# A change to a kernel

A Trainium2 kernel in raw Bass. Each change is traced through the code before it is run; then its result is given, and at the end why.

## The inputs

From the reference program:

~~~python
D_MODEL = 2048
BATCH = 1
SEQ = 256
DEPTH = 1
CHUNK = 64
SSM_EXPAND = 2
D_INNER = SSM_EXPAND * D_MODEL
SSM_HEAD_DIM = 64
SSM_HEADS = D_INNER // SSM_HEAD_DIM
SSM_GROUPS = 8
SSM_STATE = 128
CONV_K = 4
CONV_DIM = D_INNER + 2 * SSM_GROUPS * SSM_STATE
ATT_HEAD_DIM = 64
ATT_HEADS = D_MODEL // ATT_HEAD_DIM
ATT_KV_HEADS = 8
WINDOW = 128
WINDOW_CHUNKS = WINDOW // CHUNK
REL_BUCKETS = 32
REL_MAX_DIST = 128
D_FF = 4 * D_MODEL
EPS = 1e-6
Z_OFF = 0
XBC_OFF = Z_OFF + D_INNER
DT_OFF = XBC_OFF + CONV_DIM
Q_OFF = DT_OFF + SSM_HEADS
K_OFF = Q_OFF + ATT_HEADS * ATT_HEAD_DIM
V_OFF = K_OFF + ATT_KV_HEADS * ATT_HEAD_DIM
GA_OFF = V_OFF + ATT_KV_HEADS * ATT_HEAD_DIM
GB_OFF = GA_OFF + D_MODEL
IN_COLS = GB_OFF + D_MODEL
kernel_name = 'hybrid_ssd_swa_sink_encoder'
_drawn_inputs = setup_inputs
def setup_inputs(seed: int = 0) -> dict:
    key = jax.random.key(seed)
    ks = jax.random.split(key, 20)
    f32 = jnp.float32
    def nrm(k, shape, fan_in):
        return jax.random.normal(k, shape, f32) * (fan_in ** -0.5)
    x = jax.random.normal(ks[0], (BATCH, SEQ, D_MODEL), f32)
    rel_table = jax.random.normal(ks[1], (REL_BUCKETS, ATT_HEADS), f32) * 0.5
    norm1_w = 1.0 + 0.05 * jax.random.normal(ks[2], (DEPTH, D_MODEL), f32)
    w_in = nrm(ks[3], (DEPTH, D_MODEL, IN_COLS), D_MODEL)
    conv_w = nrm(ks[4], (DEPTH, CONV_K, CONV_DIM), CONV_K)
    conv_b = 0.02 * jax.random.normal(ks[5], (DEPTH, CONV_DIM), f32)
    dt0 = jnp.exp(jax.random.uniform(ks[6], (DEPTH, SSM_HEADS), f32,
                                     math.log(1e-3), math.log(1e-1)))
    dt_bias = dt0 + jnp.log(-jnp.expm1(-dt0))
    a_log = jnp.log(jax.random.uniform(ks[7], (DEPTH, SSM_HEADS), f32, 1.0, 16.0))
    d_skip = 1.0 + 0.05 * jax.random.normal(ks[8], (DEPTH, SSM_HEADS), f32)
    ssm_norm_w = 1.0 + 0.05 * jax.random.normal(ks[9], (DEPTH, D_INNER), f32)
    sinks = 0.5 * jax.random.normal(ks[10], (DEPTH, ATT_HEADS), f32)
    w_proj_ssm = nrm(ks[11], (DEPTH, D_INNER, D_MODEL), D_INNER)
    w_proj_attn = nrm(ks[12], (DEPTH, ATT_HEADS * ATT_HEAD_DIM, D_MODEL), ATT_HEADS * ATT_HEAD_DIM)
    w_out = nrm(ks[13], (DEPTH, D_MODEL, D_MODEL), D_MODEL)
    norm2_w = 1.0 + 0.05 * jax.random.normal(ks[14], (DEPTH, D_MODEL), f32)
    w_up = nrm(ks[15], (DEPTH, D_MODEL, D_FF), D_MODEL)
    w_down = nrm(ks[16], (DEPTH, D_FF, D_MODEL), D_FF)
    final_norm_w = 1.0 + 0.05 * jax.random.normal(ks[17], (D_MODEL,), f32)
    return {'x': x, 'rel_table': rel_table, 'norm1_w': norm1_w, 'w_in': w_in,
            'conv_w': conv_w, 'conv_b': conv_b, 'dt_bias': dt_bias, 'a_log': a_log,
            'd_skip': d_skip, 'ssm_norm_w': ssm_norm_w, 'sinks': sinks,
            'w_proj_ssm': w_proj_ssm, 'w_proj_attn': w_proj_attn, 'w_out': w_out,
            'norm2_w': norm2_w, 'w_up': w_up, 'w_down': w_down,
            'final_norm_w': final_norm_w}
def setup_inputs(seed=0):
    import zlib
    import numpy as np
    out = dict(_drawn_inputs(seed))
    spreads = {}
    factors = {'conv_b': 4.045, 'd_skip': 9.565, 'sinks': 8.0}
    for name, (base, spread) in spreads.items():
        noise = np.random.default_rng([zlib.crc32(name.encode()), seed]).standard_normal(out[name].shape)
        drawn = base * np.exp(spread * noise) if base else spread * noise
        out[name] = jnp.asarray(drawn.astype(out[name].dtype))
    for name, factor in factors.items():
        out[name] = (out[name] * factor).astype(out[name].dtype)
    return out
~~~

## The kernel

This version passes the check below. Parts that the changes do not touch are left out, as marked.

~~~python
from contextlib import ExitStack
import numpy as np
import concourse.bass as bass
from concourse import mybir
F32 = mybir.dt.float32
F32R = mybir.dt.float32r
ALU = mybir.AluOpType
ACT = mybir.ActivationFunctionType
AX = mybir.AxisListType
P = 128
T = 256
TB = T // P
D = 2048
DI = 4096
L = 64
NCH = T // L
SSM_H, SSM_G, NST = 64, 8, 128
HPG = SSM_H // SSM_G
ATT_H, KV, HD = 32, 8, 64
WIN = 2 * L
BUCKETS, MAX_DIST = 32, 128
DFF = 8192
EPS = 1e-6
# ... lines 24 to 32 left out
IN_COLS = GB_OFF + D
CW = 512
KT = D // P
KPU = 2
# ... lines 37 to 42 stand in the diff
C_CONVB = C_CONVW + 4 * CONV_T
C_N1 = C_CONVB + CONV_T
C_N2 = C_N1 + KT
C_SSMN = C_N2 + KT
# ... lines 47 to 53 left out
SW = 3 * P
K_ONES = K_MASK + SW
K_ALL = K_ONES + P
LINE = 192
class Lin:
    def __init__(self, c, terms=()):
        self.c, self.terms = c, tuple(terms)
    def __add__(self, k):
        return Lin(self.c + k, self.terms)
    def along(self, coef, reg):
        return Lin(self.c, self.terms + ((coef, reg),))
    def over(self, d):
        assert all(k % d == 0 for k, _ in self.terms)
        return Lin(self.c // d, [(k // d, r) for k, r in self.terms])
    def times(self, m):
        return Lin(self.c * m, [(k * m, r) for k, r in self.terms])
    def mod(self, d):
        assert all(k % d == 0 for k, _ in self.terms)
        return self.c % d
    def val(self):
        v = self.c
        for k, r in self.terms:
            v = r * k + v
        return v
def at(base, step, i):
    return Lin(base + step * i) if isinstance(i, int) else Lin(base).along(step, i)
def cut_at_off(i, size, off):
    return slice(off + i * size, off + (i + 1) * size) if isinstance(i, int) else bass.ds(i * size + off, size)
def cut_at(i, size):
    return slice(i * size, (i + 1) * size) if isinstance(i, int) else bass.ds(i * size, size)
class Chunk:
    def __init__(self, unit, units, number):
        self.unit = unit
        self.units = units
        self.end = unit + units
        self.bank = number.mod(2)
        self.turn = number.over(2)
        self.left = self.turn + 1
DT_UNITS = 2
# ... lines 93 to 98 left out
U_OUT = U_MERGE + 4 * MERGE_U - 2 * UPC
U_MLP = U_OUT + 4 * UPC
HALF_U = 8 * UPC + 4 * 2 * UPC
N_BC, N_Q, N_X, N_MERGE, N_OUT, N_MLP, HALF_N = 2, 6, 10, 28, 42, 46, 12
# ... lines 103 to 113 left out
def gb_chunk(j):
    return Chunk(at(U_MERGE - UPC, MERGE_U, j), UPC, at(N_MERGE - 1, 4, j))
def ssm_chunk(j):
    return Chunk(at(U_MERGE, MERGE_U, j), 2 * UPC, at(N_MERGE, 4, j))
def att_chunk(j):
    return Chunk(at(U_MERGE + 2 * UPC, MERGE_U, j), UPC, at(N_MERGE + 1, 4, j))
# ... lines 120 to 127 left out
def joined(a, b):
    return {u: a.get(u, []) + b.get(u, []) for u in sorted({*a, *b})}
def next_ga(j):
    return Chunk(at(U_MERGE + 3 * UPC, MERGE_U, j), UPC, at(N_MERGE + 2, 4, j))
def next_gb(j):
    return Chunk(at(U_MERGE + 4 * UPC, MERGE_U, j), UPC, at(N_MERGE + 3, 4, j))
# ... lines 134 to 146 stand in the diff
    ctx = ExitStack()
    with ctx:
        def sb(name, shape, dt=F32, stack=ctx):
            return stack.enter_context(nc.sbuf_tensor(name, shape, dt))
        def sem(name):
            return ctx.enter_context(nc.semaphore(name))
# ... lines 153 to 166 stand in the diff
        kdup = sb("kdup", [P, KV, L + T], stack=mix)
        v_win = sb("v_win", [P, NCH, CW], stack=mix)
        bias_g = sb("bias_g", [P, 4, WIN], stack=mix)
        cbm = sb("cbm", [P, SSM_G, SW], stack=mix)
# ... lines 171 to 181 left out
        cb_g = sb("cb_g", [P, SW], stack=mix)
        smx = sb("smx", [P, 5, 8], stack=mix)
        mix.close()
# ... lines 185 to 190 stand in the diff
        zs = xc
        sq = xdt[:, :, :].rearrange("p b (j t) -> p (b j) t", t=T)
        ms_g, rstd_g = sq[:, 2, :], sq[:, 3, :]
        mrg = ExitStack()
        y_lo = sb("y_lo", [P, 32, T], F32R, stack=mrg)
        att_lo = sb("att_lo", [P, KT, T], F32R, stack=mrg)
        sga = sb("sga", [P, TB, CW], stack=mrg)
        sgb = sb("sgb", [P, TB, CW], stack=mrg)
        y_hi = sb("y_hi", [P, 32, T], F32R, stack=mrg)
# ... lines 200 to 211 stand in the diff
        acc = [ctx.enter_context(nc.psum_tensor(f"acc{n}", [P, 2, 512], F32)) for n in range(2)]
        mp = ctx.enter_context(nc.psum_tensor("mp", [P, 4, 512], F32))
# ... lines 214 to 223 stand in the diff
        line_done, line_copied, skew_stored = sem("line_done"), sem("line_copied"), sem("skew_stored")
        pads_ready, kv_copied, kv_spread = sem("pads_ready"), sem("kv_copied"), sem("kv_spread")
        q_copied = sem("q_copied")
        xraw_ready, conv_step, conv_done, silu_done = sem("xraw_ready"), sem("conv_step"), sem("conv_done"), sem("silu_done")
        cb_done, cbm_ready = sem("cb_done"), sem("cbm_ready")
# ... lines 229 to 233 left out
        xT_done, xdt_ready, y_done, z_ready = sem("xT_done"), sem("xdt_ready"), sem("y_done"), sem("z_ready")
        gate_step, gated, squared, sumsq_done = sem("gate_step"), sem("gated"), sem("squared"), sem("sumsq_done")
        cb_step, fold_step, folded = sem("cb_step"), sem("fold_step"), sem("folded")
        gn_step, ms_ready, gn_ln, rstd0_ready, y_out = sem("gn_step"), sem("ms_ready"), sem("gn_ln"), sem("rstd0_ready"), sem("y_out")
        y_hi_done, y_lo_done, att_lo_done = sem("y_hi_done"), sem("y_lo_done"), sem("att_lo_done")
# ... lines 239 to 254 stand in the diff
                    sp.wait_ge(lo_ready, (n + (1 - RING)).val())
                sp.dma_start(raw[:, slot, :].rearrange("p (k c) -> p k c", k=src.shape[1]), src).then_inc(loaded[slot], 16)
            def chunk(ch, w, col, row0=0):
                for u in range(ch.units):
                    r = row0 + u * KPU * P
                    rows = w[r:r + KPU * P] if isinstance(r, int) else w[bass.ds(r, KPU * P)]
                    src = rows[:, col:col + CW] if isinstance(col, int) else rows[:, bass.ds(col, CW)]
# ... lines 262 to 286 left out
            with sp.Fori(0, 2) as half:
                with sp.Fori(0, 4) as pair:
                    for j in range(2):
# ... lines 290 to 299 stand in the diff
            pool.memset(v_win[0:L, 0, :], 0.0).then_inc(pads_ready, 1)
            pool.memset(xraw[:, :, 0:3], 0.0).then_inc(pads_ready, 1)
            def group_qkv(g):
                pool.tensor_copy(q_g[:, :, :], qatt[:, cut_at(g, 2), :]).then_inc(qkv_ready, 1)
                pool.tensor_copy(k_g[:, :], kdup[:, cut_at(g, 1), :].rearrange("p a t -> p (a t)")).then_inc(qkv_ready, 1)
# ... lines 305 to 323 left out
                group_qkv(g + 1)
            group(SSM_G - 1)
            for p in range(4):
# ... lines 327 to 332 stand in the diff
                for u in range(count):
                    for hook in (hooks or {}).get(u, ()):
                        hook()
                    m = n + u
                    slot = m.mod(RING)
                    act.wait_ge(loaded[slot], (m.over(RING) + 1).times(16).val())
                    if m.c >= RING:
                        act.wait_ge(unit_used, (m + (1 - RING)).val())
                    act.activation(w_hi[:, slot, :], raw[:, slot, :], ACT.Copy).then_inc(hi_ready, 1)
            def wait_full(ch):
# ... lines 343 to 374 stand in the diff
                act.wait_ge(line_copied, 1)
                src = bass.AP(line_sb.tensor, line_sb.offset, [list(line_sb.ap[0]), [0, L], [1, LINE]])
# ... lines 377 to 383 stand in the diff
                act.wait_ge(dt_step, 2)
                act.activation(dtw[:, 2, :], dtw[:, 1, :], ACT.Exp).then_inc(dt_act, 1)
            def dt_ln():
# ... lines 387 to 393 left out
            def load_decays(g):
                for n in range(2):
                    for half in range(2):
                        first = g * HPG + 4 * n
                        src = decay_rows[half, first:first + 4] if isinstance(first, int) else decay_rows[half, bass.ds(first, 4)]
                        src = bass.AP(src.tensor, src.offset, [[0, L], [SW, 4], [1, SW]])
                        act.dma_start(dec[n][half * L:(half + 1) * L, :, :], src).then_inc(dec_loaded, 16)
            def load_bias(g):
                for half in range(2):
                    src = bias_skew[g * 4:g * 4 + 4] if isinstance(g, int) else bias_skew[bass.ds(g * 4, 4)]
# ... lines 404 to 502 left out
            def gate(ch, dst):
                wait_full(ch)
                act.activation(dst, acc[ch.bank][:, :, :], ACT.Sigmoid).then_inc(chunk_free[ch.bank], 1)
            def cut_y(part):
# ... lines 507 to 513 left out
                else:
                    dst, src = att_hi[:, cut_at(part - 8, 4), :], qatt[:, cut_at(part - 8, 4), :]
# ... lines 516 to 522 left out
            def merge_gates(j, last):
                cut_chunk(ssm_chunk(j), {3: [lambda: gate(gb_chunk(j), sgb[:, :, :])]})
                cut_chunk(att_chunk(j))
                if not last:
                    cut_chunk(next_ga(j))
                    def gate_a():
                        act.wait_ge(chunk_free[0], ssm_chunk(j).left.val())
                        gate(next_ga(j), sga[:, :, :])
                    def sgb_used():
                        act.wait_ge(mg_done, at(2, 2, j).val())
# ... lines 533 to 554 stand in the diff
                    tiles = bass.ds(pair * 8 + 4 * j, 4)
                def relu_():
                    wait_full(ch)
                    act.activation(relu[:, :, :], banks(ch), ACT.Relu).then_inc(chunk_free[ch.bank], 1)
                    act.wait_ge(chunk_free[ch.bank], ch.left.val())
                def square_():
                    act.activation(relu2[:, :, :], relu[:, :, :], ACT.Square).then_inc(relu_sq, 1)
                    act.wait_ge(relu_sq, (q + 1).val())
                def hi_():
                    act.activation(hT_hi[:, tiles, :], relu2[:, :, :], ACT.Copy).then_inc(hT_hi_done, 1)
# ... lines 565 to 581 stand in the diff
                for u in range(count):
                    for hook in (hooks or {}).get(u, ()):
                        hook()
                    m = n + u
                    slot = m.mod(RING)
                    dve.wait_ge(hi_ready, (m + 1).val())
                    dve.tensor_tensor(w_lo[:, slot, :], raw[:, slot, :], w_hi[:, slot, :], ALU.subtract).then_inc(lo_ready, 1)
            def wait_full(ch):
# ... lines 590 to 624 stand in the diff
            def dt_a():
                dve.wait_ge(dt_act, 2)
                v = dtw[:, 0, :]
# ... lines 628 to 765 left out
                def gate():
                    dve.wait_ge(chunk_free[1], z.left.val())
                    dve.wait_ge(gate_step, at(4, 4, g).val())
                    dve.tensor_tensor(yg, yg, zs[:, :, :], ALU.mult).then_inc(gated, 1)
# ... lines 770 to 807 left out
            def merge(j, last):
                ssm, att = ssm_chunk(j), att_chunk(j)
                def mcols(b):
                    return merged[:, b, cut_at(j, CW)]
                def ssm_part():
# ... lines 813 to 816 left out
                def att_part():
                    wait_full(att)
                    dve.wait_ge(chunk_free[1], att.turn.val())
                    for b in range(TB):
                        dve.tensor_tensor(sgb[:, b, :], acc[1][:, b, :], sgb[:, b, :], ALU.mult).then_inc(mg_step if b == 0 else chunk_free[1], 1)
                    dve.wait_ge(chunk_free[0], ssm.left.val())
# ... lines 823 to 855 stand in the diff
                    tiles = bass.ds(pair * 8 + 4 * j, 4)
                def run():
# ... lines 858 to 878 stand in the diff
                if ch.turn.c > 0:
                    pe.wait_ge(chunk_free[ch.bank], ch.turn.val())
            def token_major(ch, hi, lo, hooks=None):
                nk = ch.units * KPU
                start_chunk(ch)
                for u in range(ch.units):
# ... lines 885 to 887 left out
                    slot = m.mod(RING)
                    pe.wait_ge(lo_ready, (m + 1).val())
                    for kk in range(KPU):
                        k = u * KPU + kk
                        wh, wl = (w[:, slot, kk * CW:(kk + 1) * CW] for w in (w_hi, w_lo))
                        for b in range(TB):
                            bs = slice(b * P, (b + 1) * P)
                            o = acc[ch.bank][:, b, :]
                            pe.matmul(o, hi[:, k, bs], wh, start=(k == 0), stop=False)
# ... lines 897 to 903 stand in the diff
                        hook()
                    m = ch.unit + u
                    slot = m.mod(RING)
                    pe.wait_ge(lo_ready, (m + 1).val())
                    for kk in range(KPU):
                        k = u * KPU + kk
# ... lines 910 to 938 stand in the diff
                mm.then_inc(unit_used, 1)
            pe.wait_ge(table_loaded, 32)
            pe.matmul(mp[0:ATT_H, 3, 0:LINE], relt_sb, onehot_sb, start=True, stop=True).then_inc(line_done, 1)
            feature_major(K_CHUNK)
            def dt_transposes():
                pe.wait_ge(dt_ready, 1)
                for n, tile in enumerate((8, 9)):
                    for blk in range(TB):
# ... lines 947 to 952 stand in the diff
                feature_major(bc_chunk(j))
            feature_major(q_chunk(0))
            def cb_products(groups):
                def run():
                    pe.wait_ge(silu_done, 4)
                    pe.wait_ge(tmcols_ready, 1)
                    pe.wait_ge(line_copied, 1)
                    for g in groups:
                        if g >= 4:
                            pe.wait_ge(cbm_ready, g - 3)
                        b_, c_ = bc[:, g, :], bc[:, SSM_G + g, :]
                        pe.matmul(mp[:, g % 4, 0:T], b_[:, 0:P], c_, start=True, stop=True)
                        pe.matmul(mp[:, g % 4, T:SW], b_[:, P:T], c_[:, P:T], start=True, stop=True).then_inc(cb_done, 1)
# ... lines 966 to 971 left out
            def group(g):
# ... lines 973 to 1009 left out
                def weighted_values():
                    pe.wait_ge(pT_copied, (it + 1).val())
                    for c in range(NCH):
                        for e in range(2):
                            o = mp[e * HD:(e + 1) * HD, 0, :].rearrange("p (t q) -> p t q", t=2)[:, :, c * L:(c + 1) * L]
                            pt = probsT[:, e, :].rearrange("p (b t q) -> p b t q", b=2, t=2)[:, c // 2, :, (c % 2) * L:(c % 2 + 1) * L]
                            mm = pe.matmul(o, v_g[:, c, :], pt, start=True, stop=True)
# ... lines 1017 to 1025 left out
            feature_major(z_chunk(0), part(group(0), 0))
            with pe.Fori(0, SSM_G - 1) as g:
                feature_major(next_x(g), part(group(g), UPC))
                feature_major(next_z(g), joined(part(group(g), 2 * UPC), part(group(g + 1), 0)))
# ... lines 1030 to 1036 stand in the diff
                    token_major(next_ga(j), st_hi, st_lo)
                    token_major(next_gb(j), st_hi, st_lo)
# ... lines 1039 to 1057 stand in the diff
    nb = BUCKETS // 2
    ret = (rel > 0).astype(np.int32) * nb
    n = np.abs(rel)
    exact = nb // 2
# ... lines 1062 to 1064 left out
def kernel(x, rel_table, norm1_w, w_in, conv_w, conv_b, dt_bias, a_log, d_skip, ssm_norm_w, sinks,
# ... lines 1066 to 1075 left out
    cols = np.concatenate([
# ... lines 1077 to 1081 left out
    consts = np.concatenate([np.eye(P, dtype=np.float32), tri, one, tri, one], axis=1)
# ... lines 1083 to 1101 left out
~~~

## The check

Each version is built for the chip and then run in the instruction-level simulator with its race detector on. The run must end, and the outputs must be finite and agree with the reference within bounds. A version can fail by a data race, a semaphore race, a deadlock, NaN or inf, wrong values, a read of memory that it has not written, or a refusal by the build. The simulator fills memory that was never written with NaN and refuses most reads of bytes that still belong to an earlier tile.

## Change 1, to the kernel above

~~~diff
--- before.py
+++ after.py
@@ -37,6 +37,7 @@
 UPC = KT // KPU
 RING = 4
 UE = KPU * CW
+MAIN, LAST = (slice(0, 3 * CW // 2), slice(3 * CW // 2, 3 * CW)), slice(3 * CW, D)
 MASKED = -1.0e30
 CONV_T = CONV_DIM // P
 C_CONVW = 0
@@ -134,13 +135,13 @@
 def out_chunk(j):
     return Chunk(Lin(U_OUT + j * UPC), UPC, Lin(N_OUT + j))
 def up_chunk(half, j, pair=None):
-    unit = Lin(U_MLP + j * UPC).along(HALF_U, half)
-    number = Lin(N_MLP + j).along(HALF_N, half)
+    unit = at(U_MLP + j * UPC, HALF_U, half)
+    number = at(N_MLP + j, HALF_N, half)
     if pair is not None:
         unit, number = unit.along(2 * UPC, pair), number.along(2, pair)
     return Chunk(unit, UPC, number)
 def down_chunk(half, j):
-    return Chunk(Lin(U_MLP + (8 + 2 * j) * UPC).along(HALF_U, half), 2 * UPC, Lin(N_MLP + 8 + j).along(HALF_N, half))
+    return Chunk(at(U_MLP + (8 + 2 * j) * UPC, HALF_U, half), 2 * UPC, at(N_MLP + 8 + j, HALF_N, half))
 def build(nc, x, w_in, w_ssm, w_att, w_out, w_up, w_down, rel_table, fnorm, cols_in, consts_in, onehot_in, out):
     decay_rows = nc.dram_tensor("decay_rows", (2, SSM_H, SW), F32).ap()
     bias_skew = nc.dram_tensor("bias_skew", (ATT_H, L, LINE), F32).ap()
@@ -153,14 +154,17 @@
         raw = sb("raw", [P, RING, UE])
         w_hi = sb("w_hi", [P, RING, UE], F32R)
         w_lo = sb("w_lo", [P, RING, UE], F32R)
-        st_hi = sb("st_hi", [P, KT, T], F32R)
-        st_lo = sb("st_lo", [P, KT, T], F32R)
         cols = sb("cols", [P, C_ALL])
         consts = sb("consts", [P, K_ALL])
-        stat = sb("stat", [P, 16])
+        stat = sb("stat", [P, 24])
+        sums = stat[:, 0:8].rearrange("p (b n) -> p b n", b=TB)
+        ms, root, rstd_1, newton, rstd, rstd_sq = (stat[:, n:n + TB] for n in range(8, 20, 2))
         ident = consts[:, K_ID:K_ID + P]
         mask = consts[:, K_MASK:K_MASK + SW]
         ones = consts[:, K_ONES:K_ONES + P]
+        front = ExitStack()
+        st_hi = sb("st_hi", [P, KT, T], F32R, stack=front)
+        st_lo = sb("st_lo", [P, KT, T], F32R, stack=front)
         mix = ExitStack()
         y32 = sb("y32", [P, 32, T], stack=mix)
         qatt = sb("qatt", [P, KT, T], stack=mix)
@@ -185,6 +189,8 @@
         x_tm = y32[:, 0:16, :].rearrange("p (b j) t -> p b (j t)", b=TB)
         bc = y32[:, 0:16, :]
         dtw = y32[0:SSM_H, 16:32, :]
+        unread_x = y32[:, 16:20, :].rearrange("p j t -> p (j t)")
+        diag = y32[:, 20, :].rearrange("p (b t) -> p b t", b=TB)
         line_sb = y32[0:ATT_H, 31, 0:LINE]
         relt_sb = y32[0:BUCKETS, 30, 0:ATT_H]
         onehot_sb = y32[0:BUCKETS, 30, ATT_H:ATT_H + LINE]
@@ -200,12 +206,15 @@
         att_hi = sb("att_hi", [P, KT, T], F32R, stack=mrg)
         merged = sb("merged", [P, TB, D], stack=mrg)
         mrg.close()
+        front.close()
         mlp = ExitStack()
-        h_tm = sb("h_tm", [P, TB, D], stack=mlp)
-        u2 = sb("u2", [P, TB, D], stack=mlp)
         relu = sb("relu", [P, 4, T], stack=mlp)
         relu2 = sb("relu2", [P, 4, T], stack=mlp)
         fw = sb("fw", [P, D], stack=mlp)
+        out_sb = sb("out_sb", [P, TB, D], stack=mlp)
+        h_tm = sb("h_tm", [P, TB, D], stack=mlp)
+        up_hi = sb("up_hi", [P, KT, T], F32R, stack=mlp)
+        up_lo = sb("up_lo", [P, KT, T], F32R, stack=mlp)
         hT_hi = sb("hT_hi", [P, 32, T], F32R, stack=mlp)
         hT_lo = sb("hT_lo", [P, 32, T], F32R, stack=mlp)
         mlp.close()
@@ -214,10 +223,11 @@
         loaded = [sem(f"loaded{n}") for n in range(RING)]
         hi_ready, lo_ready, unit_used = sem("hi_ready"), sem("lo_ready"), sem("unit_used")
         chunk_free = [sem(f"chunk_free{n}") for n in range(2)]
-        x_loaded, small_loaded = sem("x_loaded"), sem("small_loaded")
+        x_loaded = [sem(f"x_loaded{n}") for n in range(2 * TB)]
+        small_loaded = sem("small_loaded")
         table_loaded = sem("table_loaded")
-        ss_ready, stat_step, rstd_ready, xn_ready = sem("ss_ready"), sem("stat_step"), sem("rstd_ready"), sem("xn_ready")
-        ln_ready, ln_step = sem("ln_ready"), sem("ln_step")
+        ss_ready, stat_step, rstd_ready, diag_ready = sem("ss_ready"), sem("stat_step"), sem("rstd_ready"), sem("diag_ready")
+        root_ready, rstd_sq_ready = sem("root_ready"), sem("rstd_sq_ready")
         tr_done, st_hi_done, st_lo_done = sem("tr_done"), sem("st_hi_done"), sem("st_lo_done")
         dt_step, dt_act, dt_ready = sem("dt_step"), sem("dt_act"), sem("dt_ready")
         dtT_done, tmcols_ready, rows_stored = sem("dtT_done"), sem("tmcols_ready"), sem("rows_stored")
@@ -239,16 +249,16 @@
         qkv_ready, mg_step, mg_done = sem("qkv_ready"), sem("mg_step"), sem("mg_done")
         h_loaded, h_step, fw_loaded = sem("h_loaded"), sem("h_step"), sem("fw_loaded")
         relu_done, relu_sq, hT_hi_done, hT_lo_done = sem("relu_done"), sem("relu_sq"), sem("hT_hi_done"), sem("hT_lo_done")
-        out_ready, stored = sem("out_ready"), sem("stored")
+        fw_applied, out_ready_act, out_ready_dve, stored = sem("fw_applied"), sem("out_ready_act"), sem("out_ready_dve"), sem("stored")
         def spread(ap, *dims):
             return bass.AP(ap.tensor, ap.offset, [list(ap.ap[0])] + [list(d) for d in dims])
         block = ctx.enter_context(nc.Block())
         @block.sync
         def _(sp):
-            sp.dma_start(x_tm[:, 0, :], x[0:P, :]).then_inc(x_loaded, 16)
-            sp.dma_start(x_tm[:, 1, :], x[P:T, :]).then_inc(x_loaded, 16)
-            sp.dma_start(cols[:, :], cols_in).then_inc(small_loaded, 16)
-            sp.dma_start(consts[:, :], consts_in).then_inc(small_loaded, 16)
+            for b in range(TB):
+                for half in range(2):
+                    cs = cut_at(half, D // 2)
+                    sp.dma_start(x_tm[:, b, cs], x[b * P:(b + 1) * P, cs]).then_inc(x_loaded[2 * b + half], 16)
             def unit(n, src):
                 slot = n.mod(RING)
                 if n.c >= RING:
@@ -290,10 +300,11 @@
                         chunk(up_chunk(half, j, pair), w_up, half * (8 * CW) + (pair * (2 * CW) + j * CW))
                 for j in range(4):
                     chunk(down_chunk(half, j), w_down, j * CW, half * (DFF // 2))
-            for b in range(TB):
-                sp.wait_ge(out_ready, b + 1)
-                sp.dma_start(out[b * P:(b + 1) * P, :], u2[:, b, :]).then_inc(stored, 16)
-            sp.wait_ge(stored, 16 * TB)
+            for ready, count, b, cs in ((out_ready_dve, 1, 0, LAST), (out_ready_act, 1, 0, MAIN[0]), (out_ready_dve, 2, 1, LAST),
+                                        (out_ready_act, 2, 0, MAIN[1]), (out_ready_dve, 3, 1, MAIN[0]), (out_ready_dve, 4, 1, MAIN[1])):
+                sp.wait_ge(ready, count)
+                sp.dma_start(out[b * P:(b + 1) * P, cs], out_sb[:, b, cs]).then_inc(stored, 16)
+            sp.wait_ge(stored, 16 * 6)
         @block.gpsimd
         def _(pool):
             pool.memset(kdup[:, :, 0:L], 0.0).then_inc(pads_ready, 1)
@@ -327,6 +338,12 @@
                 pool.wait_ge(y_hi_done, 8 + p + 1)
                 s = cut_at(p, 4)
                 pool.tensor_tensor(att_lo[:, s, :], qatt[:, s, :], att_hi[:, s, :], ALU.subtract).then_inc(att_lo_done, 1)
+            pool.wait_ge(fw_loaded, 16)
+            for j in range(3):
+                ch, cs = down_chunk(1, j), cut_at(j, CW)
+                pool.wait_ge(chunk_free[ch.bank], ch.left.val())
+                for b in range(TB):
+                    pool.tensor_tensor(out_sb[:, b, cs], h_tm[:, b, cs], fw[:, cs], ALU.mult).then_inc(fw_applied, 1)
         @block.scalar
         def _(act):
             def cut(n, count, hooks=None):
@@ -343,32 +360,36 @@
                 act.wait_ge(unit_used, ch.end.val())
             def cut_chunk(ch, hooks=None):
                 cut(ch.unit, ch.units, hooks)
-            def statistics(r, src):
-                for b in range(TB):
-                    act.activation(u2_like(r)[:, b, :], src[:, b, :], ACT.Square,
-                                   accum_out=stat[:, b:b + 1]).then_inc(ss_ready, 1)
-                act.wait_ge(stat_step, 4 * r + 1)
-                act.activation(stat[:, 4:6], stat[:, 2:4], ACT.Ln).then_inc(ln_step, 1)
-                act.wait_ge(ln_step, r + 1)
-                act.activation(stat[:, 6:8], stat[:, 4:6], ACT.Exp, scale=-0.5).then_inc(ln_ready, 1)
-            def u2_like(r):
-                return (y32[:, 16:32, :].rearrange("p (b j) t -> p b (j t)", b=TB), u2, u2)[r]
-            def stationary(r, wcol):
-                for kp in range(KT // 2):
+            def squares(before, dst, src, b, n):
+                if before:
+                    act.wait_ge(ss_ready, before)
+                act.activation(dst, src, ACT.Square, accum_out=sums[:, b, n:n + 1]).then_inc(ss_ready, 1)
+            def square_root(r):
+                act.wait_ge(stat_step, 6 * r + 2)
+                act.activation(root, ms, ACT.Sqrt).then_inc(root_ready, 1)
+            def stationary(r, kps, wcol, hi):
+                for kp in kps:
                     act.wait_ge(tr_done, 8 * r + kp + 1)
                     for j in range(2):
                         k = 2 * kp + j
                         src = mp[:, kp % 4, j * T:(j + 1) * T]
                         scale = 1.0 if wcol is None else cols[:, wcol + k:wcol + k + 1]
-                        ins = act.activation(st_hi[:, k, :], src, ACT.Copy, scale=scale)
-                        ins.then_inc(st_hi_done, 1)
-            act.wait_ge(x_loaded, 32)
-            statistics(0, x_tm)
-            act.wait_ge(small_loaded, 32)
+                        act.activation(hi[:, k, :], src, ACT.Copy, scale=scale).then_inc(st_hi_done, 1)
+            act.dma_start(cols[:, :], cols_in).then_inc(small_loaded, 16)
+            act.dma_start(consts[:, :], consts_in).then_inc(small_loaded, 16)
             act.dma_start(relt_sb, rel_table).then_inc(table_loaded, 16)
             act.dma_start(onehot_sb, onehot_in).then_inc(table_loaded, 16)
-            stationary(0, C_N1)
-            cut(Lin(0), DT_UNITS)
+            act.wait_ge(small_loaded, 32)
+            act.activation(stat[:, 20:21], ones[:, 0:1], ACT.Sqrt)
+            for b in range(TB):
+                for half in range(2):
+                    act.wait_ge(x_loaded[2 * b + half], 16)
+                    squares(2 * b + half, unread_x, x_tm[:, b, cut_at(half, D // 2)], b, half)
+            square_root(0)
+            cut(Lin(0), 1)
+            stationary(0, range(0, 4), C_N1, st_hi)
+            cut(Lin(1), 1)
+            stationary(0, range(4, 8), C_N1, st_hi)
             def bias_line():
                 act.wait_ge(line_done, 1)
                 act.activation(line_sb, mp[0:ATT_H, 3, 0:LINE], ACT.Copy).then_inc(line_copied, 1)
@@ -377,7 +398,7 @@
                 act.dma_start(bias_skew, src).then_inc(skew_stored, 16)
             def dt_bias():
                 act.wait_ge(unit_used, DT_UNITS)
-                act.activation(dtw[:, 0, :], mp[0:SSM_H, 0, 0:T], ACT.Identity,
+                act.activation(dtw[:, 0, :], acc[1][0:SSM_H, 0, 0:T], ACT.Identity,
                                bias=cols[0:SSM_H, C_DTB:C_DTB + 1]).then_inc(dt_act, 1)
                 act.activation(smx[0:SSM_H, 0, 0:1], cols[0:SSM_H, C_ALOG:C_ALOG + 1], ACT.Exp).then_inc(dt_act, 1)
             def dt_exp():
@@ -533,22 +554,28 @@
                     cut_chunk(next_gb(j), {3: [gate_a], 7: [sgb_used]})
             with act.Fori(0, 3) as j:
                 merge_gates(j, False)
-            merge_gates(3, True)
-            cut(out_chunk(0).unit, RING)
-            act.wait_ge(mg_done, 8)
-            for b in range(TB):
-                act.dma_start(h_tm[:, b, :], x[b * P:(b + 1) * P, :]).then_inc(h_loaded, 16)
-            act.dma_start(fw[:, :], fnorm.partition_broadcast(P)).then_inc(fw_loaded, 16)
-            stationary(1, None)
-            cut(out_chunk(0).unit + RING, UPC - RING)
+            def merged_part(j):
+                return [lambda: stationary(1, (2 * j, 2 * j + 1), None, st_hi)]
+            def load_h():
+                wait_full(ssm_chunk(3))
+                for b in range(TB):
+                    act.dma_start(h_tm[:, b, :], x[b * P:(b + 1) * P, :]).then_inc(h_loaded, 16)
+            cut_chunk(ssm_chunk(3), {3: [lambda: gate(gb_chunk(3), sgb[:, :, :])], 7: merged_part(0), 10: merged_part(1), 13: merged_part(2)})
+            cut_chunk(att_chunk(3), {3: [load_h]})
+            def row_squares(before, ch, j, unread):
+                act.wait_ge(chunk_free[ch.bank], ch.left.val())
+                for b in range(TB):
+                    squares(before + b, unread, h_tm[:, b, cut_at(j, CW)], b, j)
+            def h_squares(j):
+                return [lambda: row_squares((2 + j) * TB, out_chunk(j), j, hT_hi[:, 0:2, :].rearrange("p j t -> p (j t)"))]
+            def h_part(j):
+                return [lambda: stationary(2, (2 * j, 2 * j + 1), C_N2, up_hi)]
+            cut_chunk(out_chunk(0), {7: merged_part(3)})
             for j in range(1, 4):
-                cut_chunk(out_chunk(j))
-            act.wait_ge(chunk_free[1], out_chunk(3).left.val())
-            statistics(1, h_tm)
-            stationary(2, C_N2)
+                cut_chunk(out_chunk(j), {4: h_squares(j - 1), 7: h_part(j - 1)})
             def up_hooks(half, j, pair=None):
                 ch = up_chunk(half, j, pair)
-                q = Lin(j).along(8, half)
+                q = at(j, 8, half)
                 tiles = cut_at(j, 4)
                 if pair is not None:
                     q = q.along(2, pair)
@@ -565,17 +592,27 @@
                 def lo_done():
                     act.wait_ge(hT_lo_done, (q + 1).val())
                 return {3: [relu_], 4: [square_], 5: [hi_], 7: [lo_done]}
-            with act.Fori(0, 2) as half:
-                cut_chunk(up_chunk(half, 0))
+            def load_fw():
+                wait_full(out_chunk(3))
+                act.dma_start(fw[:, :], fnorm.partition_broadcast(P)).then_inc(fw_loaded, 16)
+            def out_squares(j):
+                return [lambda: row_squares((6 + j) * TB, down_chunk(1, j), j, relu2[:, 0:2, :].rearrange("p j t -> p (j t)"))]
+            for half in range(2):
+                cut_chunk(up_chunk(half, 0), {3: [load_fw], 4: h_squares(3), 5: [lambda: square_root(1)], 7: h_part(3)}
+                          if half == 0 else None)
                 with act.Fori(0, 3) as pair:
                     cut_chunk(up_chunk(half, 1, pair), up_hooks(half, 0, pair))
                     cut_chunk(up_chunk(half, 2, pair), up_hooks(half, 1, pair))
                 cut_chunk(up_chunk(half, 7), up_hooks(half, 6))
                 cut_chunk(down_chunk(half, 0), up_hooks(half, 7))
                 for j in range(1, 4):
-                    cut_chunk(down_chunk(half, j))
-            act.wait_ge(chunk_free[1], N_MLP // 2 + HALF_N)
-            statistics(2, h_tm)
+                    cut_chunk(down_chunk(half, j), {4: out_squares(j - 1)} if half == 1 else None)
+            out_squares(3)[0]()
+            square_root(2)
+            act.wait_ge(rstd_ready, 3)
+            act.wait_ge(fw_applied, 3 * TB)
+            for cs in MAIN:
+                act.activation(out_sb[:, 0, cs], out_sb[:, 0, cs], ACT.Copy, scale=rstd[:, 0:1]).then_inc(out_ready_act, 1)
         @block.vector
         def _(dve):
             def cut(n, count, hooks=None):
@@ -590,35 +627,41 @@
                 dve.wait_ge(unit_used, ch.end.val())
             def cut_chunk(ch, hooks=None):
                 cut(ch.unit, ch.units, hooks)
-            def statistics(r, src, dst):
-                dve.wait_ge(ss_ready, 2 * (r + 1))
-                dve.tensor_scalar(stat[:, 2:4], stat[:, 0:2], 1.0 / D, EPS, ALU.mult, ALU.add).then_inc(stat_step, 1)
-                dve.wait_ge(ln_ready, r + 1)
-                y0, ms, t = stat[:, 6:8], stat[:, 2:4], stat[:, 8:10]
-                dve.tensor_tensor(t, y0, y0, ALU.mult).then_inc(stat_step, 1)
-                dve.wait_ge(stat_step, 4 * r + 2)
-                dve.tensor_tensor(t, t, ms, ALU.mult).then_inc(stat_step, 1)
-                dve.wait_ge(stat_step, 4 * r + 3)
-                dve.tensor_scalar(t, t, -0.5, 1.5, ALU.mult, ALU.add).then_inc(stat_step, 1)
-                dve.wait_ge(stat_step, 4 * r + 4)
-                dve.tensor_tensor(stat[:, 10:12], y0, t, ALU.mult).then_inc(rstd_ready, 1)
+            def mean_squares(r, parts, count):
+                dve.wait_ge(ss_ready, count)
+                dve.tensor_reduce(ms, sums[:, :, 0:parts], AX.X, ALU.add).then_inc(stat_step, 1)
+                dve.wait_ge(stat_step, 6 * r + 1)
+                dve.tensor_scalar(ms, ms, 1.0 / D, EPS, ALU.mult, ALU.add).then_inc(stat_step, 1)
+            def reciprocal_root(r):
+                dve.wait_ge(root_ready, r + 1)
+                dve.reciprocal(rstd_1, root).then_inc(stat_step, 1)
+                dve.wait_ge(stat_step, 6 * r + 3)
+                for b in range(TB):
+                    y0 = rstd_1[:, b:b + 1]
+                    dve.tensor_scalar(newton[:, b:b + 1], y0, y0, ms[:, b:b + 1], ALU.mult, ALU.mult).then_inc(stat_step, 1)
+                dve.wait_ge(stat_step, 6 * r + 5)
+                dve.tensor_scalar(newton, newton, -0.5, 1.5, ALU.mult, ALU.add).then_inc(stat_step, 1)
+                dve.wait_ge(stat_step, 6 * r + 6)
+                dve.tensor_tensor(rstd, rstd_1, newton, ALU.mult).then_inc(rstd_ready, 1)
                 dve.wait_ge(rstd_ready, r + 1)
-                if dst is not None:
-                    for b in range(TB):
-                        dve.tensor_scalar(dst[:, b, :], src[:, b, :], stat[:, 10 + b:11 + b], None, ALU.mult).then_inc(xn_ready, 1)
-            def stationary(r, wcol):
-                for kp in range(KT // 2):
+            def stationary(r, kps, wcol, hi, lo):
+                for kp in kps:
+                    dve.wait_ge(st_hi_done, KT * r + 2 * kp + 2)
                     for j in range(2):
                         k = 2 * kp + j
                         src = mp[:, kp % 4, j * T:(j + 1) * T]
-                        dve.wait_ge(st_hi_done, KT * r + 2 * kp + 2)
                         scale = 1.0 if wcol is None else cols[:, wcol + k:wcol + k + 1]
-                        dve.scalar_tensor_tensor(st_lo[:, k, :], src, scale, st_hi[:, k, :],
+                        dve.scalar_tensor_tensor(lo[:, k, :], src, scale, hi[:, k, :],
                                                  ALU.mult, ALU.subtract).then_inc(st_lo_done, 1)
-            statistics(0, x_tm, x_tm)
+            mean_squares(0, 2, 2 * TB)
+            reciprocal_root(0)
             dve.wait_ge(small_loaded, 32)
-            stationary(0, C_N1)
-            cut(Lin(0), DT_UNITS)
+            for b in range(TB):
+                dve.tensor_scalar(diag[:, b, :], ident, rstd[:, b:b + 1], None, ALU.mult).then_inc(diag_ready, 1)
+            cut(Lin(0), 1)
+            stationary(0, range(0, 4), C_N1, st_hi, st_lo)
+            cut(Lin(1), 1)
+            stationary(0, range(4, 8), C_N1, st_hi, st_lo)
             def step(ins, s, count):
                 ins.then_inc(s, 1)
                 dve.wait_ge(s, count)
@@ -823,33 +866,45 @@
                     dve.wait_ge(chunk_free[1], att.left.val())
                     for b in range(TB):
                         dve.tensor_tensor(mcols(b), mcols(b), sgb[:, b, :], ALU.add).then_inc(mg_done, 1)
-                cut_chunk(ssm)
-                cut_chunk(att, {3: [ssm_part]})
-                if not last:
+                if last:
+                    def merged_part(n):
+                        return [lambda: stationary(1, (2 * n, 2 * n + 1), None, st_hi, st_lo)]
+                    cut_chunk(ssm, {7: merged_part(0), 10: merged_part(1), 13: merged_part(2)})
+                    cut_chunk(att, {3: [ssm_part]})
+                    cut_chunk(out_chunk(0), {3: [att_part], 7: merged_part(3)})
+                else:
+                    cut_chunk(ssm)
+                    cut_chunk(att, {3: [ssm_part]})
                     cut_chunk(next_ga(j), {3: [att_part]})
                     cut_chunk(next_gb(j))
-                else:
-                    cut(out_chunk(0).unit, RING - 1)
-                    att_part()
-                    cut(out_chunk(0).unit + (RING - 1), 1)
             with dve.Fori(0, 3) as j:
                 merge(j, False)
             merge(3, True)
-            stationary(1, None)
             def add_to_h(ch, j):
                 wait_full(ch)
                 for b in range(TB):
                     hs = h_tm[:, b, j * CW:(j + 1) * CW]
                     dve.tensor_tensor(hs, hs, acc[ch.bank][:, b, :], ALU.add).then_inc(h_step if b == 0 else chunk_free[ch.bank], 1)
-            cut(out_chunk(0).unit + RING, UPC - RING)
+            def h_part(j):
+                return [lambda: stationary(2, (2 * j, 2 * j + 1), C_N2, up_hi, up_lo)]
             dve.wait_ge(h_loaded, 32)
             for j in range(1, 4):
-                cut_chunk(out_chunk(j), {3: [lambda: add_to_h(out_chunk(j - 1), j - 1)]})
-            add_to_h(out_chunk(3), 3)
-            statistics(1, h_tm, u2)
-            stationary(2, C_N2)
+                cut_chunk(out_chunk(j), {3: [lambda: add_to_h(out_chunk(j - 1), j - 1)], 7: h_part(j - 1)})
+            def norm_2():
+                reciprocal_root(1)
+                dve.tensor_tensor(rstd_sq, rstd, rstd, ALU.mult).then_inc(rstd_sq_ready, 1)
+                dve.wait_ge(rstd_sq_ready, 1)
+            def add_mlp(half, j):
+                ch = down_chunk(half, j)
+                def run():
+                    wait_full(ch)
+                    for b in range(TB):
+                        hs = h_tm[:, b, j * CW:(j + 1) * CW]
+                        dve.scalar_tensor_tensor(hs, acc[ch.bank][:, b, :], rstd_sq[:, b:b + 1], hs,
+                                                 ALU.mult, ALU.add).then_inc(h_step if b == 0 else chunk_free[ch.bank], 1)
+                return [run]
             def cut_h(half, j, pair=None):
-                q = Lin(j).along(8, half)
+                q = at(j, 8, half)
                 tiles = cut_at(j, 4)
                 if pair is not None:
                     q = q.along(2, pair)
@@ -858,21 +913,28 @@
                     dve.wait_ge(hT_hi_done, (q + 1).val())
                     dve.tensor_tensor(hT_lo[:, tiles, :], relu2[:, :, :], hT_hi[:, tiles, :], ALU.subtract).then_inc(hT_lo_done, 1)
                 return {6: [run]}
-            with dve.Fori(0, 2) as half:
-                cut_chunk(up_chunk(half, 0))
+            for half in range(2):
+                if half == 0:
+                    cut_chunk(up_chunk(0, 0), {3: [lambda: add_to_h(out_chunk(3), 3)], 5: [lambda: mean_squares(1, 4, 6 * TB)],
+                                               6: [norm_2], 7: h_part(3)})
+                else:
+                    cut_chunk(up_chunk(1, 0), {3: add_mlp(0, 3)})
                 with dve.Fori(0, 3) as pair:
                     cut_chunk(up_chunk(half, 1, pair), cut_h(half, 0, pair))
                     cut_chunk(up_chunk(half, 2, pair), cut_h(half, 1, pair))
                 cut_chunk(up_chunk(half, 7), cut_h(half, 6))
                 cut_chunk(down_chunk(half, 0), cut_h(half, 7))
                 for j in range(1, 4):
-                    cut_chunk(down_chunk(half, j), {3: [lambda: add_to_h(down_chunk(half, j - 1), j - 1)]})
-                add_to_h(down_chunk(half, 3), 3)
-            statistics(2, h_tm, None)
-            dve.wait_ge(fw_loaded, 16)
+                    cut_chunk(down_chunk(half, j), {3: add_mlp(half, j - 1)})
+            add_mlp(1, 3)[0]()
+            mean_squares(2, 4, 10 * TB)
+            reciprocal_root(2)
             for b in range(TB):
-                dve.scalar_tensor_tensor(u2[:, b, :], h_tm[:, b, :], stat[:, 10 + b:11 + b], fw[:, :],
-                                         ALU.mult, ALU.mult).then_inc(out_ready, 1)
+                dve.scalar_tensor_tensor(out_sb[:, b, LAST], h_tm[:, b, LAST], rstd[:, b:b + 1], fw[:, LAST],
+                                         ALU.mult, ALU.mult).then_inc(out_ready_dve, 1)
+            dve.wait_ge(fw_applied, 3 * TB)
+            for cs in MAIN:
+                dve.tensor_scalar(out_sb[:, 1, cs], out_sb[:, 1, cs], rstd[:, 1:2], None, ALU.mult).then_inc(out_ready_dve, 1)
         @block.tensor
         def _(pe):
             def start_chunk(ch):
@@ -897,7 +959,7 @@
                             pe.matmul(o, hi[:, k, bs], wl, start=False, stop=False)
                             mm = pe.matmul(o, lo[:, k, bs], wh, start=False, stop=(k == nk - 1))
                     mm.then_inc(unit_used, 1)
-            def feature_major(ch, hooks=None):
+            def feature_major(ch, hooks=None, hi=st_hi, lo=st_lo):
                 start_chunk(ch)
                 for u in range(ch.units):
                     for hook in (hooks or {}).get(u, ()):
@@ -910,29 +972,33 @@
                         for t in range(4):
                             ws = slice(kk * CW + t * P, kk * CW + (t + 1) * P)
                             o = acc[ch.bank][:, t // 2, (t % 2) * T:(t % 2 + 1) * T]
-                            pe.matmul(o, w_hi[:, slot, ws], st_hi[:, k, :], start=(k == 0 and t % 2 == 0), stop=False, skip_group_check=True)
-                            pe.matmul(o, w_hi[:, slot, ws], st_lo[:, k, :], start=False, stop=False, skip_group_check=True)
-                            mm = pe.matmul(o, w_lo[:, slot, ws], st_hi[:, k, :], start=False, stop=(k == KT - 1), skip_group_check=True)
+                            pe.matmul(o, w_hi[:, slot, ws], hi[:, k, :], start=(k == 0 and t % 2 == 0), stop=False, skip_group_check=True)
+                            pe.matmul(o, w_hi[:, slot, ws], lo[:, k, :], start=False, stop=False, skip_group_check=True)
+                            mm = pe.matmul(o, w_lo[:, slot, ws], hi[:, k, :], start=False, stop=(k == KT - 1), skip_group_check=True)
                     mm.then_inc(unit_used, 1)
-            def transposes(r, src):
-                for kp in range(KT // 2):
+            def transposes(r, kps, src):
+                for kp in kps:
                     if kp >= 4:
                         pe.wait_ge(st_lo_done, KT * r + 2 * (kp - 3))
                     for j in range(2):
                         for b in range(TB):
                             k = 2 * kp + j
-                            mm = pe.transpose(mp[:, kp % 4, j * T + b * P:j * T + (b + 1) * P], src[:, b, k * P:(k + 1) * P], ident)
+                            o, block = mp[:, kp % 4, j * T + b * P:j * T + (b + 1) * P], src[:, b, k * P:(k + 1) * P]
+                            if r == 0:
+                                mm = pe.matmul(o, block, diag[:, b, :], start=True, stop=True)
+                            else:
+                                mm = pe.transpose(o, block, ident)
                     mm.then_inc(tr_done, 1)
-                pe.wait_ge(st_lo_done, KT * (r + 1))
             pe.wait_ge(small_loaded, 32)
-            pe.wait_ge(xn_ready, 2)
-            transposes(0, x_tm)
+            pe.wait_ge(diag_ready, TB)
+            transposes(0, range(KT // 2), x_tm)
             for u in range(DT_UNITS):
+                pe.wait_ge(st_lo_done, (u + 1) * KT // DT_UNITS)
                 pe.wait_ge(lo_ready, u + 1)
                 for kk in range(UE // P):
                     k = u * (UE // P) + kk
                     ws = slice(kk * P, (kk + 1) * P)
-                    o = mp[:, 0, 0:T]
+                    o = acc[1][:, 0, 0:T]
                     pe.matmul(o, w_hi[:, u, ws], st_hi[:, k, :], start=(k == 0), stop=False)
                     pe.matmul(o, w_hi[:, u, ws], st_lo[:, k, :], start=False, stop=False)
                     mm = pe.matmul(o, w_lo[:, u, ws], st_hi[:, k, :], start=False, stop=(k == KT - 1))
@@ -947,6 +1013,7 @@
                         mm = pe.transpose(mp[:, 2, (2 * n + blk) * SSM_H:(2 * n + blk + 1) * SSM_H],
                                           dtw[:, tile, blk * P:(blk + 1) * P], ident[0:SSM_H, 0:SSM_H])
                 mm.then_inc(dtT_done, 1)
+            pe.wait_ge(dt_act, 1)
             token_major(V_CHUNK, st_hi, st_lo)
             feature_major(bc_chunk(0), {3: [dt_transposes]})
             for j in range(1, 4):
@@ -1030,7 +1097,13 @@
             token_major(ga_chunk(0), st_hi, st_lo, part(group(SSM_G - 1), UPC))
             token_major(gb_chunk(0), st_hi, st_lo)
             def merge(j, last):
-                token_major(ssm_chunk(j), y_hi, y_lo, {2 * p: [lambda p=p: pe.wait_ge(y_lo_done, p + 1)] for p in range(8)})
+                cut_parts = {2 * p: [lambda p=p: pe.wait_ge(y_lo_done, p + 1)] for p in range(8)}
+                if last:
+                    def merged_part(n):
+                        return [lambda: transposes(1, (2 * n, 2 * n + 1), merged)]
+                    pe.wait_ge(mg_done, 6)
+                    cut_parts = joined(cut_parts, {3: merged_part(0), 6: merged_part(1), 9: merged_part(2)})
+                token_major(ssm_chunk(j), y_hi, y_lo, cut_parts)
                 pe.wait_ge(att_lo_done, 4)
                 token_major(att_chunk(j), att_hi, att_lo)
                 if not last:
@@ -1039,19 +1112,30 @@
             with pe.Fori(0, 3) as j:
                 merge(j, False)
             merge(3, True)
-            pe.wait_ge(mg_done, 8)
-            transposes(1, merged)
-            for j in range(4):
-                token_major(out_chunk(j), st_hi, st_lo)
-            pe.wait_ge(xn_ready, 4)
-            transposes(2, u2)
-            with pe.Fori(0, 2) as half:
-                with pe.Fori(0, 4) as pair:
-                    for j in range(2):
-                        feature_major(up_chunk(half, j, pair))
+            def wait_lo(count):
+                return [lambda: pe.wait_ge(st_lo_done, count)]
+            def last_merged():
+                pe.wait_ge(mg_done, 8)
+                transposes(1, (6, 7), merged)
+            def h_transposes(j):
+                def run():
+                    ch = out_chunk(j)
+                    pe.wait_ge(chunk_free[ch.bank], ch.left.val())
+                    transposes(2, (2 * j, 2 * j + 1), h_tm)
+                return [run]
+            token_major(out_chunk(0), st_hi, st_lo, {0: wait_lo(KT + 12), 3: [last_merged], 6: wait_lo(2 * KT)})
+            for j in range(1, 4):
+                token_major(out_chunk(j), st_hi, st_lo, {3: h_transposes(j - 1)})
+            for half in range(2):
+                feature_major(up_chunk(half, 0), {0: wait_lo(2 * KT + 12), 3: h_transposes(3), 6: wait_lo(3 * KT)}
+                              if half == 0 else None, up_hi, up_lo)
+                with pe.Fori(0, 3) as pair:
+                    for j in range(1, 3):
+                        feature_major(up_chunk(half, j, pair), None, up_hi, up_lo)
+                feature_major(up_chunk(half, 7), None, up_hi, up_lo)
                 def all_h():
-                    pe.wait_ge(hT_lo_done, at(8, 8, half).val())
-                pe.wait_ge(hT_lo_done, at(7, 8, half).val())
+                    pe.wait_ge(hT_lo_done, 8 * (half + 1))
+                pe.wait_ge(hT_lo_done, 8 * half + 7)
                 for j in range(4):
                     token_major(down_chunk(half, j), hT_hi, hT_lo, {14: [all_h]} if j == 0 else None)
 def _t5_bucket(rel):
~~~

### Trace

**1. Hunks.**
- `MAIN, LAST`: columns 0:768, 768:1536 and 1536:2048.
- `up_chunk` and `down_chunk` take an int or register `half`.
- `stat` grows to 24 columns with new views. `st_hi`/`st_lo` move to `front`, and `unread_x` and `diag` lie in `y32`.
- MLP tiles start where `front` started; `u2` is replaced by `out_sb`, `up_hi` and `up_lo`.
- Semaphores: four `x_loaded`; `diag_ready`, `root_ready`, `rstd_sq_ready`, `fw_applied` and two `out_ready` are new.
- SP: four x loads, six stores. Pool: `out_sb = h_tm * fw` for three column chunks.
- ACT and DVE: square root with reciprocal, piecewise `stationary`, hooks, and the MLP scale deferred to `rstd_sq`.
- PE: `diag` matmul for norm 1, dt in `acc[1]`, piecewise transposes.

**2. Addresses.** KiB from the start of `front`, assuming stack order: `st_hi` 0-16, `st_lo` 16-32, `y_lo` 32-64, `att_lo` 64-80, `sga` 80-84, `sgb` 84-88, `y_hi` 88-120, `att_hi` 120-136, `merged` 136-152. New: `relu` 0-4, `relu2` 4-8, `fw` 8-16, `out_sb` 16-32, `h_tm` 32-48, `up_hi` 48-64, `up_lo` 64-80, `hT_hi` 80-112, `hT_lo` 112-144. The new set is the smaller.

**3. Norm 1.** `unread_x` is y32 tiles 16-19, 1024 columns, equal to D/2; `diag` is tile 20; the table loads go to tile 30. `ss_ready` reaches 4 and `mean_squares(0, 2, 2 * TB)` waits 4. `stat_step` per round: reduce 1, scale 2, reciprocal 3, two newton 5, affine 6. The waits 6r+1, 6r+2, 6r+3, 6r+5, 6r+6 match. The matmul gives block.T @ diag, which is the scaled transpose. dtw tile 4 is `diag`, but `dt_bias` waits `unit_used` 2, after all the `diag` reads on PE.

**4. dt units.** PE at u=0 waits `st_lo_done` 8 and uses k 0-7; at u=1 it waits 16. DVE yields 8 after unit 0 and kp 0-3. Transposes kp 4-7 wait 2, 4, 6, 8, which those provide. Could V overwrite `acc[1]` before ACT reads it? `pe.wait_ge(dt_act, 1)` stands before V, and the first `dt_act` increment is that read. The hook that calls `dt_bias` is in left-out lines.

**5. Merged transposes.** `mg_done` 6 covers j=0..2, so columns 0:1536, which kps 0-5 read. In the last ssm chunk PE transposes at hooks 3, 6, 9, and ACT and DVE consume at 7, 10, 13. ACT reaching hook 10 needs unit 9 cut, which needs `unit_used` for unit 5; PE passes that before hook 6's work blocks anything. At hook 9 PE waits `st_lo_done` 18 and 20, given by DVE's hook 7 (16+4). ACT at hook 13 needs unit 8 used, which precedes PE's hook 9. Then out chunk 0: wait 28 (three parts, 12), last transposes at 3 after `mg_done` 8 from DVE's hook 3, and wait 32 at hook 6 from DVE's hook 7. ACT's unit 6 needs only unit 2 used. No cycle forms.

**6. Loading h.** `h_tm` lies over the first half of `y_lo`. `load_h` calls `wait_full(ssm_chunk(3))`, so PE has ended its `y_lo` reads. DVE waits `h_loaded` 32 before its first add.

**7. Norm 2.** `h_squares(j)` waits (2+j)*2+b: 4,5 at j=0 and 10,11 at j=3; the total 12 equals `6 * TB`. Its discard target `hT_hi[:, 0:2]` lies on `sga`, last read by DVE's `ssm_part` ahead of the `chunk_free` waited for. Part j=2 (kps 4,5) waits `st_lo_done` 34 and 36; part 0 has brought it to 36. PE's up chunk 0 waits 44 at hook 0 and 48 at hook 6; DVE gives 44 in out chunk 3 and 48 at hook 7. ACT hook 4, DVE hook 5, ACT hook 5, DVE hook 6 form a chain and not a loop.

**8. Deferred scale.** relu(s·v)² equals s²·relu(v)² for s > 0, so `acc * rstd_sq + hs` is right per token, the token being the partition. `rstd_sq` is written once and waited for. The operands are one PSUM and one SBUF tensor, which the Trainium skill's PSUM page permits to VectorE.

**9. MLP banks.** down(0,3) is number 57, bank 1, freed by DVE in up(1,0) hook 3. The next bank-1 chunk, up(1,1), is 59 and waits for turn 29, which that free supplies. `out_squares` counts 12..19, total 20, equal to `10 * TB`; its target `relu2` is free after `lo_done`.

**10. fw.** Who orders each read of `fw` behind its load? The write is `act.dma_start(fw[:, :], fnorm.partition_broadcast(P)).then_inc(fw_loaded, 16)` in ACT's up(0,0) hook 3. Pool has `pool.wait_ge(fw_loaded, 16)`. On DVE the diff removes `dve.wait_ge(fw_loaded, 16)`, yet DVE still reads `fw[:, LAST]` in `scalar_tensor_tensor(out_sb[:, b, LAST], ..., fw[:, LAST], ...)`.

Could another wait carry the order? Before those two instructions DVE runs `add_mlp(1, 3)` (waits `unit_used`, from PE), `mean_squares` (`ss_ready`, from ACT, and its own `stat_step`) and `reciprocal_root` (`root_ready`, from ACT, and its own `stat_step` and `rstd_ready`). ACT issued the DMA but waits for nothing from it before `square_root(2)`: its `fw_applied` wait comes after. PE never waits on Pool after the fw load. Pool's only later increment is `fw_applied`, and `dve.wait_ge(fw_applied, 3 * TB)` stands after the two reads. The left-out DVE lines all precede the merge, before the load is issued.

ACT's issue of the DMA does not stand for its landing: the DMA page of the Trainium skill says that the full completion increment shows that data has landed. Nothing orders the DMA's write with DVE's read of columns 1536:2048. In time the load ends long before, so values would probably be right, but the pair is unordered.

**11. The tail otherwise.** Pool's chunk j waits `ch.left`, after DVE's add to h. ACT waits `rstd_ready` 3 and `fw_applied` 6; DVE waits 6 before MAIN. SP's counts 1, 2, 3, 4 follow DVE's issue order: LAST b=0, LAST b=1, MAIN[0], MAIN[1].

**12. Weighing.** Slots, counters and overlays close elsewhere. The one fault is the read of `fw[:, LAST]` on DVE with no wait that reaches `fw_loaded`, a write by DMA against a read by an engine, unordered on every schedule. The forecast is a report by the race detector near the end of the run; the remaining chance is that it judges by landing time.

Verdict before the run: it fails with a data race (chance of passing: 9 in 100).

### Result

The version failed with a data race.

~~~text
RaceCondition: Single-core race (core 0)
READ(fw) without proper synchronization with prior op WRITE(fw) that updates fw_loaded to 16, but this READ only waited on fw_loaded >= 0. The prior op is SDMA packets on HWDGE queue of Activation (qActDynamicHW) engines 0,1,2,3,4,5,6,7,8,9,10,11,12,13,14,15 (#61 on engine 0).
Prior Instruction I-2956 : ACT DMACopy wait:S[unit_used]>=402 out=[dt.float32@fw_set:[[2048, 128], [1, 2048]]] in=[dt.float32@in_fnorm_set:[[0, 128], [1, 2048]]] queue=qActDynamicHW mode=Copy oob_is_err=True cce_op=AluOpType.bypass single_packet=False ant_dge_precooked=True  update:S[fw_loaded]+=16
Current Instruction I-5737 : DVE TensorScalarPtr wait:S[rstd_ready]>=3 out=[dt.float32@out_sb_set+1536:[[4096, 128], [1, 512]]] in=[dt.float32@h_tm_set+1536:[[4096, 128], [1, 512]], dt.float32@stat_set+16:[[24, 128], [1, 1]], dt.float32@fw_set+1536:[[2048, 128], [1, 512]]] op0=AluOpType.mult reverse0=False op1=AluOpType.mult reverse1=False apply_transpose=False is_tensor_scalar_addr=False is_scalar_tensor_tensor=True is_tensor_tensor_scan=False negate_second_output=False  update:S[out_ready_dve]++1
~~~

## Trying a fix

Step 10 found it. READ(fw) is I-5737, DVE's product into `out_sb[:, b, LAST]`, whose own wait is `rstd_ready` 3; WRITE(fw) is I-2956, ACT's load, which brings `fw_loaded` to 16. DVE waited only for 0. DVE needs its own wait for 16 before that loop, the one the change removed.

~~~diff
--- before.py
+++ after.py
@@ -930,4 +930,5 @@
             mean_squares(2, 4, 10 * TB)
             reciprocal_root(2)
+            dve.wait_ge(fw_loaded, 16)
             for b in range(TB):
                 dve.scalar_tensor_tensor(out_sb[:, b, LAST], h_tm[:, b, LAST], rstd[:, b:b + 1], fw[:, LAST],
~~~

The load raises `fw_loaded` to 16 once, in the first half, so DVE's wait is met and orders both `LAST` products behind all packets. Pool has the same wait, and ACT and DVE reach the other columns through `fw_applied`. No count or address changes, and the load does not depend on this wait, so no cycle arises. The remaining risk is a second fault in the tail or the values, hidden because the run stopped at this read. Chance of passing: 86 in 100.

The patched version passed the check.

The pass confirms that the missing wait was the fault the check stopped at, and that no second one lay behind it in the simulator; the patched version was not run on a chip. The patch cures the fault: DVE waits for the full count ahead of both `LAST` products. It gives up no part of the change. The printed code shows no other place to mend, since Pool has its own wait.

## Why change 1 failed

The deciding rule is in the Trainium skill's DMA page: only the full completion increment shows that data has landed. In the kernel before the change, DVE's own wait for the load stood directly before the final scaling, where DVE made every read of `fw`.

On a chip nothing guarantees the order either. The load is issued in the first up chunk and the read follows both MLP halves, so stale data is unlikely; not run.

The trace in hindsight. The trace's forecast was right, and step 10 decided it.

Step 10 has false words: "The left-out DVE lines all precede the merge". The body of `ssm_part`, inside `merge`, is also left out; it still runs before the load is issued, so the finding holds.

Recounted and sound: `st_lo_done` 18, 20, 28, 34, 36, 44, 48; `ss_ready` 12 and 20; chunks 57 and 59, turn 29; the KiB map.

Step 4 left `dt_bias`'s call, and step 7 the last read of `sga`, to unprinted lines. The patched version, which adds only the wait, settles the doubts on slots, counts and deadlock for the simulator.

To carry over. When part of an engine's use of a loaded buffer moves to another engine and the load's wait moves with it, check every read left behind: each needs that wait, or something else that orders it behind the load, before the read and not after.
